# A change to a kernel

A Trainium2 kernel in raw Bass for eight cores. Each change is traced through the code before it is run; then its result is given, and at the end why.

## The inputs

From the reference program:

~~~python
D_MODEL = 1024
BATCH = 2
SEQ = 8192
DEPTH = 1
CHUNK = 64
MIX_WIDTH = D_MODEL
A_WIDTH = MIX_WIDTH // 2
B_WIDTH = MIX_WIDTH - A_WIDTH
GMLP_BLOCK = 128
A_HEADS = 4
A_HEAD_DIM = A_WIDTH // A_HEADS
CONV_WIDTH = 31
FFN_HIDDEN = ((8 * D_MODEL + 3 * 256 - 1) // (3 * 256)) * 256
IN_WIDTH = 2 * A_WIDTH + 2 * B_WIDTH
RMS_EPS = 1e-6
LN_EPS = 1e-5
def setup_inputs(seed: int = 0) -> dict:
    key = jax.random.key(seed)
    ks = jax.random.split(key, 20)
    f32 = jnp.float32
    d = D_MODEL
    inp = {}
    inp['x'] = jax.random.normal(ks[0], (BATCH, SEQ, d), f32)
    inp['norm1_g'] = 1.0 + 0.05 * jax.random.normal(ks[1], (d,), f32)
    inp['w_in'] = jax.random.normal(ks[2], (d, IN_WIDTH), f32) * d ** -0.5
    inp['gmlp_ln_g'] = 1.0 + 0.05 * jax.random.normal(ks[3], (A_WIDTH,), f32)
    inp['gmlp_ln_b'] = 0.02 * jax.random.normal(ks[4], (A_WIDTH,), f32)
    inp['gmlp_w_s'] = jax.random.normal(ks[5], (A_HEADS, GMLP_BLOCK, GMLP_BLOCK), f32) * GMLP_BLOCK ** -0.5
    inp['gmlp_b_s'] = 1.0 + 0.1 * jax.random.normal(ks[6], (A_HEADS, GMLP_BLOCK), f32)
    inp['conv_w'] = jax.random.normal(ks[7], (CONV_WIDTH, B_WIDTH), f32) * CONV_WIDTH ** -0.5
    inp['conv_b'] = 0.02 * jax.random.normal(ks[8], (B_WIDTH,), f32)
    inp['conv_ln_g'] = 1.0 + 0.05 * jax.random.normal(ks[9], (B_WIDTH,), f32)
    inp['conv_ln_b'] = 0.02 * jax.random.normal(ks[10], (B_WIDTH,), f32)
    inp['w_out'] = jax.random.normal(ks[11], (MIX_WIDTH, d), f32) * MIX_WIDTH ** -0.5
    inp['norm2_g'] = 1.0 + 0.05 * jax.random.normal(ks[12], (d,), f32)
    inp['w_gate'] = jax.random.normal(ks[13], (d, FFN_HIDDEN), f32) * d ** -0.5
    inp['w_up'] = jax.random.normal(ks[14], (d, FFN_HIDDEN), f32) * d ** -0.5
    inp['w_down'] = jax.random.normal(ks[15], (FFN_HIDDEN, d), f32) * FFN_HIDDEN ** -0.5
    inp['final_norm_g'] = 1.0 + 0.05 * jax.random.normal(ks[16], (d,), f32)
    return inp
~~~

## The kernel

This version passes the check below. Parts that the changes do not touch are left out, as marked.

~~~python
import numpy as np
from contextlib import ExitStack
import concourse.bass as bass
import concourse.mybir as mybir
from concourse.bass_utils import run_bass_kernel_spmd
F32 = mybir.dt.float32
BF16 = mybir.dt.bfloat16
AF = mybir.ActivationFunctionType
ALU = mybir.AluOpType
NCORES = 8
D = 1024
TOK = 2048
NT = TOK // 128
# ... lines 14 to 26 left out
HALO = 32
CW = 31
QUADS = 8
HSC = 540
RMS_EPS = 1e-6
LN_EPS = 1e-5
# ... lines 33 to 44 stand in the diff
def build_program():
    nc = bass.Bass("TRN2", target_bir_lowering=False)
    def din(name, shape, dt=F32):
        return nc.dram_tensor(name, list(shape), dt, kind="ExternalInput").ap()
    x_d = din("x", [TOK, D])
    xh_d = din("xh", [HALO, D])
    win_d = din("w_in", [128, 4 * 4096])
    wout_d = din("w_out", [8, 128, D])
    wg_d = din("w_gate", [128, FH * 8])
    wu_d = din("w_up", [128, FH * 8])
    wd_d = din("w_down", [128, FH // 128 * D])
# ... lines 56 to 58 left out
    wst_d = din("wst", [128, 512])
# ... lines 60 to 67 left out
    with ExitStack() as stack:
# ... lines 69 to 85 left out
        def sb(shape, dt):
            return place(region(int(np.prod(shape[1:])) * (4 if dt == F32 else 2)), shape, dt)
        def bank(i, n=512):
            return psall[:, i * 512:i * 512 + n]
        def bank16(i):
            return bank(i).bitcast(BF16)
        xres = sb([128, NT, D], F32)
        o_slot = [region(8192) for _ in range(2)]
        xsT = [place(o, [128, 8, 512], BF16) for o in o_slot]
# ... lines 95 to 101 stand in the diff
        hs = sb([128, 16, HSC], BF16)
        o_cw = region(8192)
        cw = place(o_cw, [128, 16 * QUADS, 32], BF16)
        cpk = sb([128, C_END], F32)
# ... lines 106 to 108 left out
        grow = sb([128, D], F32)
        stats = sb([128, 256], F32)
        o_xs = region(4096)
        xs = [place(o_xs + 2048 * i, [128, D], BF16) for i in range(2)]
        o_v = region(8192)
        vb = [place(o_v + 2048 * i, [128, 512], F32) for i in range(2)]
# ... lines 115 to 117 left out
        tmp = place(o_u + 4096, [128, 512], F32)
# ... lines 119 to 127 left out
        wstf = tmp.rearrange("p (h i) -> p h i", h=4)
        bsb = uT[0].rearrange("p (h i) -> p h i", h=4)
        ones = uT[1][:, 0:128]
        g1row = place(o_out, [128, D], F32)
        bsrow = place(o_out + 4096, [128, 512], F32)
        sigh = place(o_out + 8192, [128, 128], F32)
# ... lines 134 to 142 left out
        g3row = place(o_xs, [128, D], F32)
        ot = [place(o_out + 4096 * i, [128, D], F32) for i in range(4)]
        identf = cpk[:, C_ID:C_ID + 128]
        ss1, ss2, ss3 = stats[:, 0:17], stats[:, 17:33], stats[:, 33:49]
        r1, r2, r3 = stats[:, 49:66], stats[:, 66:82], stats[:, 82:98]
        mvv, mvc = stats[:, 98:130], stats[:, 130:162]
        rv, rc = stats[:, 162:178], stats[:, 178:194]
        bnv = [stats[:, 194 + 6 * i:200 + 6 * i] for i in range(2)]
        bnc = [stats[:, 206 + 6 * i:212 + 6 * i] for i in range(2)]
        eps = [stats[:, 218 + i:219 + i] for i in range(2)]
# ... lines 153 to 158 stand in the diff
        def dma_T(n):
            return s[f"d_T{n % 2}"], 16 * ((n - HALO_N - 1) // 2 + 1)
        def glu_of(g, k):
            return 4 * g + k
        def staging(m):
            if m in (2, 3):
                return hst2[m - 2], s[f"d_hst{m}"], 16
            return hst[m % 2], s[f"d_hst{m % 2}"], 16 * ((m - 4) // 2 + 2 if m >= 4 else 1)
        def load_count(p):
# ... lines 168 to 173 stand in the diff
        ZU_BANKS = [2, 3, 2, 3]
        F_BANKS = [4, 6, 4, 6]
        F3_BANKS = [0, 6, 0, 6]
        PG_BANKS, PU_BANKS = [2, 3], [4, 5]
        PD_BANKS = [6, 0]
        def sync_program(sp):
            def load_x_first(t):
                sp.dma_start(out=xres[:, t, :], in_=x_v[:, t, :]).then_inc(s[f"d_x{t}"], 16)
            sp.dma_start(out=g1row[0:1, :], in_=rows_d[0:1, 0:D]).then_inc(s["d_g1"], 16)
            load_x_first(0)
            sp.dma_start(out=cpk[:], in_=cpk_d).then_inc(s["d_cpk"], 16)
            load_x_first(1)
            sp.dma_start(out=bsrow[0:1, :], in_=bsb_d[0:1, :]).then_inc(s["d_bs"], 16)
# ... lines 187 to 193 stand in the diff
                m = glu_of(g, k)
                lo = HALO + 512 * g
                sp.wait_ge(s["v_glu"], m + 1)
                buf, done, _ = staging(m)
                sp.dma_start(out=h_d[128 * k:128 * k + 128, lo:lo + 512], in_=buf).then_inc(done, 16)
            def load_hs(g, hf):
                for k in (2 * hf, 2 * hf + 1):
                    _, done, value = staging(glu_of(g, k))
                    sp.wait_ge(done, value)
                if g == 0:
                    sp.wait_ge(s["d_hsth"], 16)
                else:
                    sp.wait_ge(s["p_cv"], 4 * (g - 1) + 2 * hf + 2)
                for sh in range(4):
                    lo = 512 * g + HALO - 28 - sh
                    sp.dma_start(out=hs[32 * sh:32 * sh + 32, 8 * hf:8 * hf + 8, :],
                                 in_=h_v[:, 8 * hf:8 * hf + 8, lo:lo + HSC]).then_inc(s[f"d_hs{hf}"], 16)
            def transpose_tile(n):
                sp.wait_ge(s["v_xs"], n + 1)
                if n <= NT:
                    g, j = (n - 1) // 4, (n - 1) % 4
                    out = xsT[g % 2]
                    if g >= 2:
                        sp.wait_ge(s["p_E1"], 4 * (g - 1))
                else:
                    g, j = (n - 1 - NT) // 4, (n - 1) % 4
                    out = hnT[g]
                    if g != 1:
                        sp.wait_ge(s["p_E1"], {0: 12, 2: 16, 3: 16}[g])
                    else:
# ... lines 224 to 238 stand in the diff
            transpose_tile(tile_of(6))
            transpose_tile(tile_of(7))
            load_hs(0, 0)
            load_hs(0, 1)
            for g in range(1, NG):
                if g == NG - 1:
                    sp.wait_ge(s["v_xs"], NT + 1)
                    sp.dma_start(out=grow[:], in_=rows_d[:, D:2 * D]).then_inc(s["d_g2"], 16)
                store_h(g, 0)
# ... lines 248 to 251 left out
                if g < NG - 1:
                    for k in range(4):
                        sp.wait_ge(s["a_sq1"], tile_of(4 * g + k) + 1)
# ... lines 255 to 278 left out
        def pool_program(gp):
            n_eps = [0]
            def rsqrt(out, var, e, done, npart=128):
# ... lines 282 to 285 left out
                gp.wait_ge(s["g_eps"], n_eps[0])
                gp.tensor_tensor(out=out, in0=eps[i][0:npart, :], in1=half[0:npart, :], op=ALU.pow).then_inc(s[done], 1)
            def x_rsqrt(n):
                npart = HALO if n == HALO_N else 128
                gp.wait_ge(s["a_sq1"], n + 1)
                rsqrt(r1[0:npart, n:n + 1], ss1[0:npart, n:n + 1], RMS_EPS, "g_r1", npart)
            def v_rsqrt(t):
                gp.wait_ge(s["v_vst"], t + 1)
                rsqrt(rv[:, t:t + 1], mvv[:, 2 * t + 1:2 * t + 2], LN_EPS, "g_rv")
            def c_rsqrt(t):
                gp.wait_ge(s["v_cst"], t + 1)
                rsqrt(rc[:, t:t + 1], mvc[:, 2 * t + 1:2 * t + 2], LN_EPS, "g_rc")
                gp.wait_ge(s["g_rc"], t + 1)
                gp.tensor_scalar(out=nc_[:, t:t + 1], in0=mvc[:, 2 * t:2 * t + 1], scalar1=rc[:, t:t + 1], scalar2=-1.0,
                                 op0=ALU.mult, op1=ALU.mult).then_inc(s["g_nc"], 1)
            def h_rsqrt(t):
                gp.wait_ge(s["a_sq2"], t + 1)
                rsqrt(r2[:, t:t + 1], ss2[:, t:t + 1], RMS_EPS, "g_r2")
# ... lines 304 to 318 stand in the diff
                    gp.wait_ge(s["p_gu"], 2 * NG * OFFS[p - 1])
                parts = ((0, HEAD, f"d_wa_{b}"), (HEAD, n, f"d_wb_{b}"))
                if p == 0:
                    parts = (parts[0], (HEAD, HEAD + 1, "d_wm"), (HEAD + 1, n, "d_wb_0"))
                for lo, hi, done in parts:
                    if p == 0 and lo == HEAD:
                        gp.wait_ge(s["d_hs1"], 64 * NG)
                    lo, hi = 1024 * lo, 1024 * hi
                    gp.dma_start(out=wgb[b][:, lo:hi], in_=wg_d[:, f0 + lo:f0 + hi]).then_inc(s[done], 16)
                    gp.dma_start(out=wub[b][:, lo:hi], in_=wu_d[:, f0 + lo:f0 + hi]).then_inc(s[done], 16)
            def load_down(p):
                b, n, f0 = p % 2, PORTIONS[p], OFFS[p] * 1024
# ... lines 331 to 352 stand in the diff
                if i == 1:
                    for hf in range(2):
                        gp.wait_ge(s[f"d_hs{hf}"], 64)
                    gp.dma_start(out=wout, in_=wout_d.rearrange("c p n -> p c n")).then_inc(s["d_wout"], 16)
# ... lines 357 to 362 left out
                else:
                    gp.wait_ge(s["p_zu"], 4 * NG)
# ... lines 365 to 370 left out
            gp.wait_ge(*dma_T(1 + NT + 9))
# ... lines 372 to 374 left out
            for n in range(2 * NT - 1, 2 * NT + 1):
                gp.wait_ge(*dma_T(n))
            for p in range(1, NP):
                load_gate_up(p)
# ... lines 379 to 385 stand in the diff
                for b in banks:
                    if b in held:
                        pe.wait_ge(*held[b])
            def transposes(n, b, npart=128):
                wait_bank(b)
                pe.wait_ge(s["v_xs"], n + 1)
                for dc in range(8):
                    ins = pe.transpose(out=bank16(b)[:, dc * 128:dc * 128 + npart],
                                       in_=xs[n % 2][0:npart, dc * 128:(dc + 1) * 128],
                                       identity=identb[0:npart, 0:npart])
                ins.then_inc(s["p_T"], 1)
# ... lines 397 to 420 stand in the diff
            def z_v(g, j):
                t, b = 4 * g + j, ZV_BANKS[j]
# ... lines 423 to 429 stand in the diff
            def spatial(g, h):
                b = SP_BANKS[h]
                wait_bank(b)
                pe.wait_ge(s["v_wst"], 2)
                for j in range(4):
                    pe.wait_ge(s["v_vn"], 4 * g + j + 1)
                    ins = pe.matmul(bank(b)[:, 128 * j:128 * j + 128], lhsT=vn[j][:, 128 * h:128 * h + 128],
                                    rhs=wsT[:, h, :], start=True, stop=True)
                ins.then_inc(s["p_sp"], 1)
                held[b] = (s["v_tmp"], 4 * g + h + 1)
            def z_u(g, h):
                b = ZU_BANKS[h]
# ... lines 442 to 448 stand in the diff
            def conv(g, k):
                b = k % 2
                wait_bank(b)
                pe.wait_ge(s["v_cw"], 1)
                pe.wait_ge(s[f"d_hs{k // 2}"], 64 * (g + 1))
                for q in range(QUADS):
                    for j in range(4):
                        ins = pe.matmul(bank(b)[32 * j:32 * j + 32, :], lhsT=cw[:, (4 * k + j) * QUADS + q, :],
                                        rhs=hs[:, 4 * k + j, 28 - 4 * q:28 - 4 * q + 512],
                                        start=(q == 0), stop=(q == QUADS - 1), tile_position=(0, 32 * j))
                ins.then_inc(s["p_cv"], 1)
                held[b] = (s["a_cT"], 4 * g + k + 1)
            def stage_E1(g):
                for ks in (range(3), range(3, 4)):
                    pe.wait_ge(s["a_cT"], 4 * g + ks[-1] + 1)
                    for j in range(4):
# ... lines 465 to 467 left out
                        for k in ks:
                            ins = pe.transpose(out=bank(b)[:, 128 * k:128 * k + 128],
# ... lines 470 to 473 left out
            def stage_E2(g):
                wait_bank(*E2_BANKS)
                for j in range(4):
                    pe.wait_ge(s["a_cn"], 4 * g + j + 1)
                    for k in range(4):
                        b, lo = E2_BANKS[k], 512 * (k % 2)
                        ins = pe.transpose(out=bank16(b)[:, lo + 128 * j:lo + 128 * j + 128],
# ... lines 481 to 484 left out
            def stage_F(g, j):
# ... lines 486 to 489 left out
                for hf in range(2):
                    for ec in (4, 5, 6, 7, 0, 1, 2, 3):
# ... lines 492 to 494 left out
                        ins = pe.matmul(bank(b + hf), lhsT=side[:, 128 * j:128 * j + 128],
# ... lines 496 to 498 left out
            def gate_up(ui, c):
# ... lines 500 to 508 left out
                for wt, bk, done in ((wgb[b], PG_BANKS[m % 2], "a_sl"), (wub[b], PU_BANKS[m % 2], "v_act")):
                    wait_bank(bk)
                    for dc in range(8):
                        ins = pe.matmul(bank(bk), lhsT=wt[:, 1024 * c + 128 * dc:1024 * c + 128 * dc + 128], rhs=hnT[g][:, dc, :],
# ... lines 513 to 515 left out
            def down(ui, j):
# ... lines 517 to 521 left out
                for hf in range(2):
                    for c in range(n):
                        ins = pe.matmul(bank(bk + hf), lhsT=actT[ui % 2][:, c, 128 * j:128 * j + 128],
# ... lines 525 to 527 left out
            def down_last(j):
                bk = PD_BANKS[j % 2]
                wait_bank(bk, bk + 1)
                for hf in range(2):
                    for i, (ui, c) in enumerate(LAST):
                        p = UNITS[ui][0]
                        if j == 0 and hf == 0:
                            pe.wait_ge(s[f"d_wd_{p % 2}"], 16 * load_count(p))
                            pe.wait_ge(s["v_act"], CHUNKS[ui] + c + 1)
                        ins = pe.matmul(bank(bk + hf), lhsT=actT[ui % 2][:, c, 128 * j:128 * j + 128],
                                        rhs=wdb[p % 2][:, 1024 * c + 512 * hf:1024 * c + 512 * hf + 512],
                                        start=(i == 0), stop=(i == len(LAST) - 1))
                    if j == 3 and hf == 0:
                        ins.then_inc(s["p_lh"], 1)
                ins.then_inc(s["p_dn"], 1)
                held[bk] = held[bk + 1] = (s["v_acc"], 4 * (NU - 2) + j + 1)
            pe.wait_ge(s["v_ones"], 1)
            pe.wait_ge(s["d_g1"], 16)
            for hf in range(2):
# ... lines 547 to 595 stand in the diff
                    for k in range(4):
                        conv(g, k)
                    stage_E1(g)
                    z_b(i, 1)
                    z_b(i, 2)
                    stage_E2(g)
                    z_b(i, 3)
# ... lines 603 to 631 left out
        def scalar_program(act):
# ... lines 633 to 639 left out
            def x_square(t):
                act.wait_ge(s[f"d_x{t % 4}"], 16 * (t // 4 + 1))
                n = tile_of(t)
                square(xres[:, t, :], 128, ss1[:, n:n + 1], "a_sq1", n + 1)
# ... lines 644 to 646 left out
            def y_square(t):
                if t < NT - 1:
                    act.wait_ge(s["v_acc"], FINAL + t + 1)
                    square(xres[:, t, :], 128, ss3[:, t:t + 1], "a_sq3", t + 1)
                else:
                    act.wait_ge(s["v_lh"], 1)
                    square(xres[:, t, 0:512], 128, ss3[:, t:t + 1], "a_sq3", t + 1)
                    act.wait_ge(s["v_acc"], FINAL + t + 1)
                    square(xres[:, t, 512:1024], 128, ss3h, "a_lh", 1)
            def evacuate(n, b, npart=128):
# ... lines 657 to 659 left out
                else:
                    out = xsT[0][:, :, 128 * n:128 * n + 128]
                act.copy(out=out, in_=bank16(b).rearrange("p (c t) -> p c t", c=8)[:, :, 0:npart]).then_inc(s["a_T"], 1)
            def gelu_v(t):
                act.wait_ge(s["p_zv"], t + 1)
                if t >= 2:
# ... lines 666 to 672 stand in the diff
                    act.wait_ge(s["v_ya"], 4 * g + h - 1)
                else:
                    act.wait_ge(s["v_bias"], 1)
                act.activation(out=uT[h % 2], in_=bank(ZU_BANKS[h]), func=AF.Gelu_apprx_tanh).then_inc(s["a_gu"], 1)
            def tanh(m, b):
                act.wait_ge(s["p_zb"], 2 * m + 1)
                if m >= 2:
                    act.wait_ge(s["v_glu"], m - 1)
                act.activation(out=sig[m % 2], in_=bank(b), func=AF.Tanh, scale=0.5).then_inc(s["a_th"], 1)
            def evacuate_conv(g, k):
                act.wait_ge(s["p_cv"], 4 * g + k + 1)
                act.activation(out=cT[g % 2][:, k, :], in_=bank(k % 2), func=AF.Identity,
                               bias=cpk[:, C_CB + k:C_CB + k + 1], scale=1.0).then_inc(s["a_cT"], 1)
            def c_normal(t):
# ... lines 687 to 694 left out
                act.activation(out=cn[j], in_=bank(E1_BANKS[j]), func=AF.Identity, scale=rc[:, t:t + 1],
                               bias=nc_[:, t:t + 1]).then_inc(s["a_cn"], 1)
            def silu_conv(g, k):
                lo = 512 * (k % 2)
# ... lines 699 to 701 left out
                act.activation(out=yTb[:, k, :], in_=bank16(E2_BANKS[k])[:, lo:lo + 512], func=AF.Silu,
                               scale=cpk[:, C_LG + k:C_LG + k + 1], bias=cpk[:, C_LB + k:C_LB + k + 1]).then_inc(s["a_si"], 1)
            def silu(ui, c):
                m = CHUNKS[ui] + c
                act.wait_ge(s["p_gu"], 2 * m + 1)
                if m >= 2:
                    act.wait_ge(s["v_act"], m - 1)
                act.activation(out=sl[m % 2], in_=bank(PG_BANKS[m % 2]), func=AF.Silu).then_inc(s["a_sl"], 1)
            act.wait_ge(s["v_ones"], 1)
# ... lines 711 to 718 stand in the diff
            evacuate(1, 1)
            x_square(3)
            evacuate(2, 0)
# ... lines 722 to 742 stand in the diff
                        evacuate_conv(g, k)
                    c_normal(4 * g)
                    tanh(glu_of(i, 1), ZB_BANKS[1][0])
# ... lines 746 to 748 left out
                    tanh(glu_of(i, 2), ZB_BANKS[2][0])
                    for k in range(4):
                        silu_conv(g, k)
# ... lines 752 to 757 stand in the diff
                    for j in range(4):
                        h_square(4 * g + j)
            g = NG - 1
# ... lines 761 to 776 left out
            for ui in range(2, NU):
                for c in range(PORTIONS[UNITS[ui][0]]):
                    silu(ui, c)
# ... lines 780 to 791 stand in the diff
            def step(ins):
                small[0] += 1
                ins.then_inc(s["v_small"], 1)
            def after_small():
                dve.wait_ge(s["v_small"], small[0])
            def scale_xs(n, src, rr, npart=128, row=grow):
                if n - 2 > HALO_N:
                    dve.wait_ge(*dma_T(n - 2))
                elif n >= 2:
                    dve.wait_ge(s["p_T"], n - 1)
                dve.scalar_tensor_tensor(out=xs[n % 2][0:npart, :], in0=src, scalar=rr, in1=row[0:npart, :], op0=ALU.mult,
                                         op1=ALU.mult).then_inc(s["v_xs"], 1)
# ... lines 804 to 810 stand in the diff
                scale_xs(1 + NT + t, xres[:, t, :], r2[:, t:t + 1])
            def glu(m, b):
                dve.wait_ge(s["a_th"], m + 1)
                dve.wait_ge(s["p_zb"], 2 * m + 2)
                if m >= 4:
                    _, done, value = staging(m)
                    dve.wait_ge(done, value - 16)
                dve.scalar_tensor_tensor(out=staging(m)[0], in0=sig[m % 2], scalar=1.0, in1=bank(b), op0=ALU.add,
                                         op1=ALU.mult).then_inc(s["v_glu"], 1)
            def v_stats(t):
                dve.wait_ge(s["a_gv"], t + 1)
# ... lines 822 to 856 left out
                dve.tensor_tensor(out=xres[:, t, :], in0=xres[:, t, :], in1=bank(b, 1024), op=ALU.add).then_inc(s["v_res"], 1)
            def multiply(ui, c):
# ... lines 859 to 863 left out
                dve.tensor_tensor(out=actT[ui % 2][:, c, :], in0=sl[m % 2], in1=bank(PU_BANKS[m % 2]),
                                  op=ALU.mult).then_inc(s["v_act"], 1)
            def accumulate(ui, j):
                t = 4 * UNITS[ui][1] + j
                dve.wait_ge(s["p_dn"], 4 * ui + j + 1)
                dve.tensor_tensor(out=xres[:, t, :], in0=xres[:, t, :], in1=bank(PD_BANKS[j % 2], 1024),
                                  op=ALU.add).then_inc(s["v_acc"], 1)
            def accumulate_last(j):
                t, bk = NT - 4 + j, PD_BANKS[j % 2]
                if j == 3:
                    dve.wait_ge(s["p_lh"], 1)
                    dve.tensor_tensor(out=xres[:, t, 0:512], in0=xres[:, t, 0:512], in1=bank(bk), op=ALU.add).then_inc(
                        s["v_lh"], 1)
                    dve.wait_ge(s["p_dn"], 4 * (NU - 2) + j + 1)
                    dve.tensor_tensor(out=xres[:, t, 512:1024], in0=xres[:, t, 512:1024], in1=bank(bk + 1),
                                      op=ALU.add).then_inc(s["v_acc"], 1)
                else:
                    dve.wait_ge(s["p_dn"], 4 * (NU - 2) + j + 1)
                    dve.tensor_tensor(out=xres[:, t, :], in0=xres[:, t, :], in1=bank(bk, 1024), op=ALU.add).then_inc(
# ... lines 883 to 899 stand in the diff
                    dve.wait_ge(s["d_g3"], 16)
                if t >= 4:
                    dve.wait_ge(s[f"d_y{t % 4}"], 16 * (t // 4))
                dve.scalar_tensor_tensor(out=ot[t % 4], in0=xres[:, t, :], scalar=r3[:, t:t + 1], in1=g3row[:],
                                         op0=ALU.mult, op1=ALU.mult).then_inc(s["v_out"], 1)
            dve.memset(ones, 1.0).then_inc(s["v_ones"], 1)
            dve.wait_ge(s["d_cpk"], 16)
# ... lines 907 to 919 stand in the diff
                v_stats(4 * i + 1)
# ... lines 921 to 942 stand in the diff
                    for h in range(4):
                        ins = dve.scalar_tensor_tensor(out=biasT[:, h, :], in0=bank(7)[:, 128 * h:128 * h + 128],
                                                       scalar=cpk[:, C_LNB + h:C_LNB + h + 1], in1=bsb[:, h, :],
                                                       op0=ALU.mult, op1=ALU.add)
# ... lines 947 to 953 stand in the diff
                    glu(glu_of(i, 0), ZB_BANKS[0][1])
                    for j in range(4):
                        c_stats(4 * g + j)
                    glu(glu_of(i, 1), ZB_BANKS[1][1])
                    if i + 1 == NG:
                        hn_tile(1)
                    glu(glu_of(i, 2), ZB_BANKS[2][1])
                    if i + 1 == NG:
                        hn_tile(2)
# ... lines 963 to 980 stand in the diff
                            xs_tile(4 * (i + 1) + j)
                        elif j < 2 and i + 1 == NG:
# ... lines 983 to 1034 left out
def kernel(x, norm1_g, w_in, gmlp_ln_g, gmlp_ln_b, gmlp_w_s, gmlp_b_s, conv_w, conv_b,
# ... lines 1036 to 1038 left out
    B, SEQ, _ = x.shape
    xf = x.reshape(B * SEQ, D)
    cores_per_batch = NCORES // B
    def row(v):
# ... lines 1043 to 1049 left out
    cpk = np.zeros((128, C_END), np.float32)
    cpk[:, C_LG:C_LG + 4] = cols(conv_ln_g)
    cpk[:, C_LB:C_LB + 4] = cols(conv_ln_b)
    cpk[:, C_CB:C_CB + 4] = cols(conv_b)
    cpk[:, C_GT:C_GT + 4] = cols(gmlp_ln_g)
    cpk[:, C_LNB:C_LNB + 4] = cols(gmlp_ln_b)
    cpk[:, C_CWQ:C_CWQ + 16 * QUADS] = cwq
    cpk[:, C_ID:C_ID + 128] = np.eye(128, dtype=np.float32)
    cpk[:, C_ID32:C_ID32 + 32] = np.tile(np.eye(32, dtype=np.float32), (4, 1))
    wst = np.ascontiguousarray(f(gmlp_w_s).transpose(2, 0, 1).reshape(128, 512))
    bsb = np.ascontiguousarray(row(gmlp_b_s))
    def by_rows(w, width):
# ... lines 1062 to 1070 stand in the diff
    for c in range(NCORES):
        r0 = c * TOK
        if c % cores_per_batch == 0:
            xh = np.zeros((HALO, D), np.float32)
        else:
            xh = np.ascontiguousarray(xf[r0 - HALO:r0])
        m = dict(shared)
        m["x"] = np.ascontiguousarray(xf[r0:r0 + TOK])
# ... lines 1079 to 1084 left out
~~~

## The check

Each version is built for the chip and then run in the instruction-level simulator with its race detector on. The run must end, and the outputs must be finite and agree with the reference within bounds. A version can fail by a data race, a semaphore race, a deadlock, NaN or inf, wrong values, a read of memory that it has not written, or a refusal by the build. The simulator fills memory that was never written with NaN and refuses most reads of bytes that still belong to an earlier tile.

## Change 1, to the kernel above

~~~diff
--- before.py
+++ after.py
@@ -33,12 +33,12 @@
 C_LG, C_LB, C_CB, C_GT, C_LNB, C_CWQ, C_ID, C_ID32 = 0, 4, 8, 12, 16, 20, 148, 276
 C_END = 308
 SEMS = (
-    "d_cpk", "d_g1", "d_xh", "d_x0", "d_x1", "d_x2", "d_x3", "d_wb0", "d_wb1", "d_wv0", "d_wv1", "d_wu", "d_wst", "d_bs", "d_wout",
+    "d_cpk", "d_g1", "d_xh", "d_x0", "d_x1", "d_x2", "d_x3", "d_wb0", "d_wb1", "d_wb2", "d_wb3", "d_wv0", "d_wv1", "d_wu", "d_wst", "d_bs", "d_wout",
     "d_g2", "d_g3", "d_wa_0", "d_wa_1", "d_wb_0", "d_wb_1", "d_wm", "d_wd_0", "d_wd_1", "d_hsth", "d_hst0", "d_hst1", "d_hst2", "d_hst3", "d_hs0", "d_hs1",
     "d_T0", "d_T1", "d_y0", "d_y1", "d_y2", "d_y3", "d_yh",
-    "a_warm", "a_bs", "a_sq1", "a_T", "a_gv", "a_gu", "a_th", "a_thh", "a_cT", "a_cn", "a_si", "a_sq2", "a_sl", "a_sq3", "a_lh", "a_oh",
+    "a_warm", "a_bs", "a_sq1", "a_T", "a_gv", "a_gu", "a_th", "a_thh", "a_cT", "a_cn", "a_si", "a_sq2", "a_sl", "a_sq3", "a_lh", "a_std",
     "v_small", "v_grow", "v_cw", "v_wst", "v_ones", "v_bias", "v_xs", "v_glu", "v_gluh", "v_vst", "v_vn", "v_tmp", "v_ya", "v_cst",
-    "v_res", "v_act", "v_acc", "v_lh", "v_og", "v_out",
+    "v_res", "v_act", "v_acc", "v_lh", "v_eps", "v_r3", "v_out",
     "p_T", "p_g", "p_bs", "p_rs", "p_zh", "p_zb", "p_zv", "p_sp", "p_zu", "p_cv", "p_E1", "p_E2", "p_F", "p_gu", "p_dn", "p_lh",
     "g_half", "g_eps", "g_r1", "g_rv", "g_rc", "g_nc", "g_r2", "g_r3",
 )
@@ -95,7 +95,9 @@
         cT = [place(o, [128, 4, 512], F32) for o in o_slot]
         o_win = region(32768)
         win_f = place(o_win, [128, 4 * 4096], BF16)
-        win = win_f.rearrange("p (q c n) -> p q c n", q=4, c=8)
+        win_b = win_f[:, 0:8192].rearrange("p (k c n) -> p k c n", k=4, c=8)
+        win_v = win_f[:, 8192:12288].rearrange("p (c n) -> p c n", c=8)
+        win_u = win_f[:, 12288:16384].rearrange("p (c n) -> p c n", c=8)
         o_wout = region(16384)
         wout_f = place(o_wout, [128, 8 * D], BF16)
         wout = wout_f.rearrange("p (c n) -> p c n", c=8)
@@ -153,6 +155,8 @@
         nc_ = stats[:, 224:240]
         half = stats[:, 220:221]
         ss3h = stats[:, 221:222]
+        ss3e = stats[:, 222:223]
+        std = stats[:, 223:224]
         HALO_N = 4
         def tile_of(t):
             return t if t < 4 else t + 1
@@ -168,6 +172,7 @@
             return p // 2 + 1
         ZB_BANKS = [(2, 3), (4, 5), (2, 3), (4, 5)]
         ZV_BANKS = [2, 3, 4, 5]
+        ZV0_BANKS = [6, 7, 0, 1]
         E1_BANKS = [6, 7, 0, 1]
         E2_BANKS = [6, 6, 7, 7]
         SP_BANKS = [0, 1, 0, 1]
@@ -187,7 +192,6 @@
             load_x_first(2)
             load_x_first(3)
             sp.dma_start(out=xh[0:HALO, :], in_=xh_d).then_inc(s["d_xh"], 16)
-            sp.dma_start(out=wstf[:], in_=wst_d.rearrange("p (h i) -> p h i", h=4)).then_inc(s["d_wst"], 16)
             def load_x(t):
                 sp.dma_start(out=xres[:, t, :], in_=x_v[:, t, :]).then_inc(s[f"d_x{t % 4}"], 16)
             def store_h(g, k):
@@ -224,15 +228,17 @@
                         sp.wait_ge(s["p_sp"], 16)
                 sp.dma_start_transpose(out=out[:, :, 128 * j:128 * j + 128], in_=xs[n % 2]).then_inc(s[f"d_T{n % 2}"], 16)
             sp.wait_ge(s["d_wb0"], 16)
+            sp.dma_start(out=wstf[:], in_=wst_d.rearrange("p (h i) -> p h i", h=4)).then_inc(s["d_wst"], 16)
+            store_h(0, 0)
+            store_h(0, 1)
+            sp.wait_ge(s["d_wb3"], 16)
             sp.wait_ge(s["a_sq1"], 4)
             for k in range(4):
                 load_x(4 + k)
-            store_h(0, 0)
-            store_h(0, 1)
+            store_h(0, 2)
             sp.wait_ge(s["v_gluh"], 1)
             sp.dma_start(out=h_d[:, 0:HALO].rearrange("(k c) t -> c k t", c=128),
                          in_=hsth.rearrange("p (k t) -> p k t", k=4)).then_inc(s["d_hsth"], 16)
-            store_h(0, 2)
             transpose_tile(tile_of(4))
             store_h(0, 3)
             transpose_tile(tile_of(5))
@@ -304,15 +310,6 @@
             def y_rsqrt(t):
                 gp.wait_ge(s["a_sq3"], t + 1)
                 rsqrt(r3[:, t:t + 1], ss3[:, t:t + 1], RMS_EPS, "g_r3")
-            def y_rsqrt_last():
-                gp.wait_ge(s["a_sq3"], NT)
-                gp.wait_ge(s["a_lh"], 1)
-                i = n_eps[0] % 2
-                gp.tensor_scalar(out=eps[i], in0=ss3[:, NT - 1:NT], scalar1=ss3h, scalar2=RMS_EPS, op0=ALU.add,
-                                 op1=ALU.add).then_inc(s["g_eps"], 1)
-                n_eps[0] += 1
-                gp.wait_ge(s["g_eps"], n_eps[0])
-                gp.tensor_tensor(out=r3[:, NT - 1:NT], in0=eps[i], in1=half, op=ALU.pow).then_inc(s["g_r3"], 1)
             def load_gate_up(p):
                 b, n, f0 = p % 2, PORTIONS[p], OFFS[p] * 1024
                 if p >= 2:
@@ -331,22 +328,23 @@
                 if p >= 2:
                     gp.wait_ge(s["p_dn"], 4 * NG * (p - 1))
                 gp.dma_start(out=wdb[b][:, 0:1024 * n], in_=wd_d[:, f0:f0 + 1024 * n]).then_inc(s[f"d_wd_{b}"], 16)
-            def load_win(q, lo, hi, done):
-                lo, hi = 4096 * q + lo, 4096 * q + hi
+            def load_win(lo, hi, done):
                 gp.dma_start(out=win_f[:, lo:hi], in_=win_d[:, lo:hi]).then_inc(s[done], 16)
             gp.memset(half, -0.5).then_inc(s["g_half"], 1)
             gp.wait_ge(s["g_half"], 1)
-            gp.wait_ge(s["d_x0"], 16)
-            load_win(0, 0, 2048, "d_wv0")
             x_rsqrt(0)
-            load_win(0, 2048, 4096, "d_wv1")
+            gp.wait_ge(s["d_x1"], 16)
+            load_win(0, 2048, "d_wb0")
             x_rsqrt(1)
-            load_win(1, 0, 4096, "d_wb0")
+            load_win(2048, 4096, "d_wb1")
             x_rsqrt(2)
-            load_win(2, 0, 4096, "d_wb1")
+            load_win(8192, 10240, "d_wv0")
             x_rsqrt(3)
-            load_win(3, 0, 4096, "d_wu")
+            load_win(10240, 12288, "d_wv1")
             x_rsqrt(4)
+            load_win(4096, 6144, "d_wb2")
+            load_win(6144, 8192, "d_wb3")
+            load_win(12288, 16384, "d_wu")
             for i in range(NG):
                 for j in range(4):
                     v_rsqrt(4 * i + j)
@@ -379,7 +377,6 @@
                 load_down(p)
             for t in range(NT - 1):
                 y_rsqrt(t)
-            y_rsqrt_last()
         def tensor_program(pe):
             held = {}
             def wait_bank(*banks):
@@ -397,24 +394,36 @@
                 held[b] = (s["a_T"], n + 1)
             def z_b(g, k):
                 m = glu_of(g, k)
-                pe.wait_ge(s[f"d_wb{k // 2}"], 16)
+                pe.wait_ge(s[f"d_wb{k}"], 16)
                 bg, ba = ZB_BANKS[k]
-                for b, c0 in ((bg, 256 + 128 * (k % 2)), (ba, 128 * (k % 2))):
+                for b, c0 in ((bg, 128), (ba, 0)):
                     wait_bank(b)
                     for dc in range(8):
-                        ins = pe.matmul(bank(b), lhsT=win[:, 1 + k // 2, dc, c0:c0 + 128], rhs=xsT[g % 2][:, dc, :],
+                        ins = pe.matmul(bank(b), lhsT=win_b[:, k, dc, c0:c0 + 128], rhs=xsT[g % 2][:, dc, :],
                                         start=(dc == 0), stop=(dc == 7))
                     ins.then_inc(s["p_zb"], 1)
                     held[b] = (s["v_glu"], m + 1)
+            def z_b_first():
+                pe.wait_ge(s["d_wb0"], 16)
+                bg, ba = ZB_BANKS[0]
+                wait_bank(bg, ba)
+                for hf in range(2):
+                    pe.wait_ge(s["a_T"], 2 * hf + 2)
+                    for b, c0 in ((bg, 128), (ba, 0)):
+                        for dc in range(8):
+                            ins = pe.matmul(bank(b)[:, 256 * hf:256 * hf + 256], lhsT=win_b[:, 0, dc, c0:c0 + 128],
+                                            rhs=xsT[0][:, dc, 256 * hf:256 * hf + 256], start=(dc == 0), stop=(dc == 7))
+                        if hf == 1:
+                            ins.then_inc(s["p_zb"], 1)
+                            held[b] = (s["v_glu"], 1)
             def z_halo():
                 wait_bank(6, 7)
                 pe.wait_ge(s["a_T"], HALO_N + 1)
-                pe.wait_ge(s["d_wb0"], 16)
-                pe.wait_ge(s["d_wb1"], 16)
                 for k in range(4):
-                    for b, c0 in ((6, 256 + 128 * (k % 2)), (7, 128 * (k % 2))):
+                    pe.wait_ge(s[f"d_wb{k}"], 16)
+                    for b, c0 in ((6, 128), (7, 0)):
                         for dc in range(8):
-                            ins = pe.matmul(bank(b)[:, HALO * k:HALO * k + HALO], lhsT=win[:, 1 + k // 2, dc, c0:c0 + 128],
+                            ins = pe.matmul(bank(b)[:, HALO * k:HALO * k + HALO], lhsT=win_b[:, k, dc, c0:c0 + 128],
                                             rhs=xsTh[:, dc, :], start=(dc == 0), stop=(dc == 7))
                 ins.then_inc(s["p_zh"], 1)
                 held[6] = held[7] = (s["v_gluh"], 1)
@@ -423,7 +432,7 @@
                 wait_bank(b)
                 pe.wait_ge(*dma_T(tile_of(t)))
                 for dc in range(8):
-                    ins = pe.matmul(bank(b), lhsT=xsT[g % 2][:, dc, 128 * j:128 * j + 128], rhs=win[:, 0, dc, :],
+                    ins = pe.matmul(bank(b), lhsT=xsT[g % 2][:, dc, 128 * j:128 * j + 128], rhs=win_v[:, dc, :],
                                     start=(dc == 0), stop=(dc == 7))
                 ins.then_inc(s["p_zv"], 1)
                 held[b] = (s["a_gv"], t + 1)
@@ -442,7 +451,7 @@
                 wait_bank(b)
                 pe.wait_ge(s["d_wu"], 16)
                 for dc in range(8):
-                    ins = pe.matmul(bank(b), lhsT=win[:, 3, dc, 128 * h:128 * h + 128], rhs=xsT[g % 2][:, dc, :],
+                    ins = pe.matmul(bank(b), lhsT=win_u[:, dc, 128 * h:128 * h + 128], rhs=xsT[g % 2][:, dc, :],
                                     start=(dc == 0), stop=(dc == 7))
                 ins.then_inc(s["p_zu"], 1)
                 held[b] = (s["a_gu"], 4 * g + h + 1)
@@ -547,49 +556,42 @@
                 ins = pe.matmul(bank(4 + hf), lhsT=ones[0:1, :], rhs=g1row[0:1, 512 * hf:512 * hf + 512], start=True, stop=True)
             ins.then_inc(s["p_g"], 1)
             held[4] = held[5] = (s["v_grow"], 1)
-            pe.wait_ge(s["d_bs"], 16)
-            pe.matmul(bank(6), lhsT=ones[0:1, :], rhs=bsrow[0:1, :], start=True, stop=True).then_inc(s["p_bs"], 1)
-            held[6] = (s["a_bs"], 1)
             pe.wait_ge(s["v_small"], 1)
             def z_v_half(j, hf):
-                b = ZV_BANKS[j]
+                b = ZV0_BANKS[j]
                 pe.wait_ge(s[f"d_wv{hf}"], 16)
                 if hf == 0:
                     wait_bank(b)
-                    pe.wait_ge(s["a_T"], j + 1)
                 for dc in range(4 * hf, 4 * hf + 4):
-                    ins = pe.matmul(bank(b), lhsT=xsT[0][:, dc, 128 * j:128 * j + 128], rhs=win[:, 0, dc, :],
+                    ins = pe.matmul(bank(b), lhsT=xsT[0][:, dc, 128 * j:128 * j + 128], rhs=win_v[:, dc, :],
                                     start=(dc == 0), stop=(dc == 7))
                 if hf == 1:
                     ins.then_inc(s["p_zv"], 1)
                     held[b] = (s["a_gv"], j + 1)
             transposes(0, 0)
             transposes(1, 1)
-            z_v_half(0, 0)
+            pe.wait_ge(s["d_bs"], 16)
+            pe.matmul(bank(6), lhsT=ones[0:1, :], rhs=bsrow[0:1, :], start=True, stop=True).then_inc(s["p_bs"], 1)
+            held[6] = (s["a_bs"], 1)
             transposes(2, 0)
-            z_v_half(1, 0)
             transposes(3, 1)
-            z_v_half(2, 0)
-            z_v_half(0, 1)
-            z_v_half(1, 1)
+            z_b_first()
             transposes(HALO_N, 0, HALO)
-            z_v_half(3, 0)
-            z_v_half(2, 1)
-            z_v_half(3, 1)
+            z_b(0, 1)
+            for hf in range(2):
+                for j in range(4):
+                    z_v_half(j, hf)
+            z_b(0, 2)
+            z_halo()
+            pe.wait_ge(s["v_ones"], 1)
+            pe.wait_ge(s["v_wst"], 2)
+            wait_bank(7)
+            pe.matmul(bank(7), lhsT=ones, rhs=tmp, start=True, stop=True).then_inc(s["p_rs"], 1)
+            held[7] = (s["v_bias"], 1)
+            z_b(0, 3)
             for i in range(NG):
                 g = i - 1
-                if i == 0:
-                    for k in range(4):
-                        if k == 2:
-                            z_halo()
-                        if k == 3:
-                            pe.wait_ge(s["v_ones"], 1)
-                            pe.wait_ge(s["v_wst"], 2)
-                            wait_bank(7)
-                            pe.matmul(bank(7), lhsT=ones, rhs=tmp, start=True, stop=True).then_inc(s["p_rs"], 1)
-                            held[7] = (s["v_bias"], 1)
-                        z_b(0, k)
-                else:
+                if i >= 1:
                     for j in range(4):
                         z_v(i, j)
                     z_b(i, 0)
@@ -666,7 +668,7 @@
                     act.wait_ge(s["v_vn"], t - 1)
                 else:
                     act.wait_ge(s["v_xs"], HALO_N + 1)
-                act.activation(out=vb[t % 2], in_=bank(ZV_BANKS[t % 4]), func=AF.Gelu_apprx_tanh).then_inc(s["a_gv"], 1)
+                act.activation(out=vb[t % 2], in_=bank((ZV0_BANKS if t < 4 else ZV_BANKS)[t % 4]), func=AF.Gelu_apprx_tanh).then_inc(s["a_gv"], 1)
             def gelu_u(g, h):
                 act.wait_ge(s["p_zu"], 4 * g + h + 1)
                 if 4 * g + h >= 2:
@@ -711,8 +713,6 @@
             act.activation(out=junk[:, 0:128], in_=ones, func=AF.Square, scale=1.0 / 32.0).then_inc(s["a_warm"], 1)
             last_square.append((s["a_warm"], 1))
             x_square(0)
-            act.wait_ge(s["p_bs"], 1)
-            act.copy(out=bsb, in_=bank(6).rearrange("p (h i) -> p h i", h=4)).then_inc(s["a_bs"], 1)
             x_square(1)
             evacuate(0, 0)
             x_square(2)
@@ -722,21 +722,24 @@
             act.wait_ge(s["d_xh"], 16)
             square(xh[0:HALO, :], HALO, ss1[0:HALO, HALO_N:HALO_N + 1], "a_sq1", HALO_N + 1)
             evacuate(3, 1)
+            act.wait_ge(s["p_bs"], 1)
+            act.copy(out=bsb, in_=bank(6).rearrange("p (h i) -> p h i", h=4)).then_inc(s["a_bs"], 1)
+            tanh(glu_of(0, 0), ZB_BANKS[0][0])
             evacuate(HALO_N, 0, HALO)
             act.wait_ge(s["d_cpk"], 16)
+            tanh(glu_of(0, 1), ZB_BANKS[1][0])
             for i in range(NG):
                 g = i - 1
                 for j in range(4):
                     gelu_v(4 * i + j)
                 if i == 0:
-                    for k in range(4):
-                        if k == 2:
-                            act.wait_ge(s["p_zh"], 1)
-                            act.activation(out=sigh, in_=bank(6, 128), func=AF.Tanh, scale=0.5).then_inc(s["a_thh"], 1)
-                        tanh(glu_of(0, k), ZB_BANKS[k][0])
-                        if k >= 2:
-                            x_square(2 * k)
-                            x_square(2 * k + 1)
+                    tanh(glu_of(0, 2), ZB_BANKS[2][0])
+                    act.wait_ge(s["p_zh"], 1)
+                    act.activation(out=sigh, in_=bank(6, 128), func=AF.Tanh, scale=0.5).then_inc(s["a_thh"], 1)
+                    x_square(4)
+                    tanh(glu_of(0, 3), ZB_BANKS[3][0])
+                    x_square(5)
+                    x_square(6)
                 else:
                     tanh(glu_of(i, 0), ZB_BANKS[0][0])
                     for k in range(4):
@@ -752,6 +755,8 @@
                     tanh(glu_of(i, 3), ZB_BANKS[3][0])
                 for h in range(4):
                     gelu_u(i, h)
+                    if i == 0 and h == 0:
+                        x_square(7)
                     if 1 <= i < NG - 1:
                         x_square(4 * (i + 1) + h)
                 if i >= 1:
@@ -780,12 +785,15 @@
                     if c < 4 and NU - 5 <= ui - 1 < NU - 2:
                         y_square(4 * (ui - 1 - NU + 5) + c)
             for j in range(4):
+                if j == 2:
+                    act.wait_ge(s["a_sq3"], 1)
+                    act.activation(out=std, in_=ss3[:, 0:1], func=AF.Sqrt, scale=1.0).then_inc(s["a_std"], 1)
                 y_square(NT - 4 + j)
-            act.wait_ge(s["v_og"], 1)
-            act.wait_ge(s["g_r3"], NT)
-            act.activation(out=ot[3][:, 512:1024], in_=ot[3][:, 512:1024], func=AF.Identity,
-                           scale=r3[:, NT - 1:NT]).then_inc(s["a_oh"], 1)
-            act.wait_ge(s["a_oh"], 1)
+            act.wait_ge(s["a_lh"], 1)
+            act.wait_ge(s["v_eps"], 1)
+            act.wait_ge(s["a_std"], 1)
+            act.activation(out=std, in_=ss3h, func=AF.Sqrt, scale=1.0, bias=ss3e).then_inc(s["a_std"], 1)
+            act.wait_ge(s["v_out"], NT + 1)
             act.dma_start(out=y_v[:, NT - 1, 512:1024], in_=ot[3][:, 512:1024]).then_inc(s["d_yh"], 16)
         def vector_program(dve):
             small = [0]
@@ -804,7 +812,7 @@
             def xs_tile(t):
                 n = tile_of(t)
                 dve.wait_ge(s["g_r1"], n + 1)
-                scale_xs(n, xres[:, t, :], r1[:, n:n + 1], row=bank(4, 1024) if t < 2 else grow)
+                scale_xs(n, xres[:, t, :], r1[:, n:n + 1], row=bank(4, 1024) if t == 0 else grow)
             def hn_tile(t):
                 dve.wait_ge(s["g_r2"], t + 1)
                 dve.wait_ge(s["d_g2"], 16)
@@ -883,17 +891,19 @@
                         s["v_acc"], 1)
             def output_last():
                 t = NT - 1
-                dve.wait_ge(s["d_y3"], 16 * (t // 4))
+                dve.wait_ge(s["a_sq3"], NT)
+                dve.tensor_scalar(out=ss3e, in0=ss3[:, t:t + 1], scalar1=RMS_EPS, scalar2=1.0, op0=ALU.add,
+                                  op1=ALU.mult).then_inc(s["v_eps"], 1)
+                output(NT - 2)
+                dve.wait_ge(s["a_std"], 2)
+                dve.reciprocal(out=r3[:, t:t + 1], in_=std).then_inc(s["v_r3"], 1)
+                dve.wait_ge(s["v_r3"], 1)
                 dve.wait_ge(s["v_lh"], 1)
                 dve.wait_ge(s["v_acc"], FINAL + NT)
-                for hf in (1, 0):
-                    dve.tensor_tensor(out=ot[3][:, 512 * hf:512 * hf + 512], in0=xres[:, t, 512 * hf:512 * hf + 512],
-                                      in1=g3row[:, 512 * hf:512 * hf + 512], op=ALU.mult).then_inc(s["v_og"], 1)
-                output(NT - 2)
-                dve.wait_ge(s["g_r3"], NT)
-                dve.wait_ge(s["v_og"], 2)
-                dve.tensor_scalar(out=ot[3][:, 0:512], in0=ot[3][:, 0:512], scalar1=r3[:, t:t + 1], scalar2=1.0,
-                                  op0=ALU.mult, op1=ALU.mult).then_inc(s["v_out"], 1)
+                dve.wait_ge(s["d_y3"], 16 * (t // 4))
+                for lo in (0, 512):
+                    dve.scalar_tensor_tensor(out=ot[3][:, lo:lo + 512], in0=xres[:, t, lo:lo + 512], scalar=r3[:, t:t + 1],
+                                             in1=g3row[:, lo:lo + 512], op0=ALU.mult, op1=ALU.mult).then_inc(s["v_out"], 1)
             def output(t):
                 dve.wait_ge(s["g_r3"], t + 1)
                 if t == 0:
@@ -907,13 +917,19 @@
             step(dve.tensor_copy(out=identb[:], in_=identf))
             dve.wait_ge(s["p_g"], 1)
             xs_tile(0)
-            xs_tile(1)
             dve.tensor_copy(out=grow[:], in_=bank(4, 1024)).then_inc(s["v_grow"], 1)
             dve.wait_ge(s["v_grow"], 1)
+            xs_tile(1)
             xs_tile(2)
             xs_tile(3)
             dve.wait_ge(s["g_r1"], HALO_N + 1)
             scale_xs(HALO_N, xh[0:HALO, :], r1[0:HALO, HALO_N:HALO_N + 1], HALO)
+            id_b = cpk[:, C_ID32:C_ID32 + 32].unsqueeze(1).broadcast_to([128, 16 * QUADS, 32])
+            cw_b = cpk[:, C_CWQ:C_CWQ + 16 * QUADS].unsqueeze(2).broadcast_to([128, 16 * QUADS, 32])
+            dve.scalar_tensor_tensor(out=cw[:], in0=cw_b, scalar=0.5, in1=id_b, op0=ALU.mult, op1=ALU.mult).then_inc(
+                s["v_cw"], 1)
+            glu(glu_of(0, 0), ZB_BANKS[0][1])
+            glu(glu_of(0, 1), ZB_BANKS[1][1])
             for i in range(NG):
                 g = i - 1
                 v_stats(4 * i)
@@ -921,22 +937,19 @@
                 v_normal(4 * i)
                 v_stats(4 * i + 2)
                 v_normal(4 * i + 1)
-                if i == 0:
-                    glu(glu_of(0, 0), ZB_BANKS[0][1])
                 v_stats(4 * i + 3)
                 v_normal(4 * i + 2)
                 v_normal(4 * i + 3)
                 if i == 0:
-                    glu(glu_of(0, 1), ZB_BANKS[1][1])
                     dve.wait_ge(s["d_wst"], 16)
                     dve.memset(wstf[64:128, :, 0:64], 0.0).then_inc(s["v_wst"], 1)
                     dve.wait_ge(s["v_wst"], 1)
                     dve.tensor_copy(out=wsT[:], in_=wstf).then_inc(s["v_wst"], 1)
+                    glu(glu_of(0, 2), ZB_BANKS[2][1])
                     dve.wait_ge(s["a_thh"], 1)
                     dve.wait_ge(s["p_zh"], 1)
                     dve.scalar_tensor_tensor(out=hsth, in0=sigh, scalar=1.0, in1=bank(7, 128), op0=ALU.add,
                                              op1=ALU.mult).then_inc(s["v_gluh"], 1)
-                    glu(glu_of(0, 2), ZB_BANKS[2][1])
                     dve.wait_ge(s["v_wst"], 2)
                     dve.wait_ge(s["p_rs"], 1)
                     dve.wait_ge(s["a_bs"], 1)
@@ -947,7 +960,6 @@
                     ins.then_inc(s["v_bias"], 1)
                     xs_tile(4)
                     glu(glu_of(0, 3), ZB_BANKS[3][1])
-                    xs_tile(5)
                 else:
                     if i + 1 == NG:
                         hn_tile(0)
@@ -963,18 +975,16 @@
                     glu(glu_of(i, 3), ZB_BANKS[3][1])
                 for h in range(4):
                     gate_u(i, h)
-                    if i == 0 and h < 2:
-                        xs_tile(6 + h)
+                    if i == 0 and h == 0:
+                        xs_tile(5)
+                    elif i == 0 and h == 1:
+                        xs_tile(6)
+                        xs_tile(7)
                     elif h % 2 == 1 and 1 <= i < NG - 1:
                         xs_tile(4 * (i + 1) + h // 2)
                     elif h == 1 and i == NG - 1:
                         hn_tile(3)
-                if i == 0:
-                    id_b = cpk[:, C_ID32:C_ID32 + 32].unsqueeze(1).broadcast_to([128, 16 * QUADS, 32])
-                    cw_b = cpk[:, C_CWQ:C_CWQ + 16 * QUADS].unsqueeze(2).broadcast_to([128, 16 * QUADS, 32])
-                    dve.scalar_tensor_tensor(out=cw[:], in0=cw_b, scalar=0.5, in1=id_b, op0=ALU.mult, op1=ALU.mult).then_inc(
-                        s["v_cw"], 1)
-                else:
+                if i >= 1:
                     for j in range(4):
                         residual(4 * g + j)
                         if j >= 2 and i + 1 < NG:
@@ -1062,9 +1072,10 @@
         w = f(w).reshape(-1, 128, w.shape[1] // width, width)
         return np.ascontiguousarray(w.transpose(1, 2, 0, 3)).reshape(128, -1)
     wi = f(w_in)
-    wi = np.concatenate([wi[:, 512:1024], wi[:, 1024:1280], wi[:, 1536:1792], wi[:, 1280:1536], wi[:, 1792:2048],
-                         wi[:, 0:512]], axis=1)
-    shared = {"w_in": by_rows(wi, 512), "w_out": f(w_out).reshape(8, 128, D), "w_gate": by_rows(w_gate, 128),
+    glu = [wi[:, c:c + 128] for k in range(4) for c in (1024 + 128 * k, 1536 + 128 * k)]
+    wi = np.concatenate([by_rows(np.concatenate(glu, axis=1), 256), by_rows(wi[:, 512:1024], 512),
+                         by_rows(wi[:, 0:512], 512)], axis=1)
+    shared = {"w_in": wi, "w_out": f(w_out).reshape(8, 128, D), "w_gate": by_rows(w_gate, 128),
               "w_up": by_rows(w_up, 128), "w_down": by_rows(w_down, D),
               "rows": rows, "cpk": cpk, "wst": wst, "bsb": bsb}
     in_maps = []
~~~

### Trace

1. The diff, in its order.
 - SEMS: adds `d_wb2`, `d_wb3`, `a_std`, `v_eps`, `v_r3`; drops `a_oh`, `v_og`.
 - Views: `win` becomes `win_b`, `win_v`, `win_u` over `win_f`. Stats columns 222 and 223 become `ss3e` and `std`. `ZV0_BANKS = [6, 7, 0, 1]` is new.
 - SP: the `wstf` load follows `d_wb0`; the stores of h parts 0 and 1 precede `load_x(4..7)`, which now also waits on `d_wb3`; `store_h(0, 2)` precedes the halo store.
 - Pool: `y_rsqrt_last` is gone; the loads of `win_f` are re-cut and reordered; a wait on `d_x1` replaces that on `d_x0`.
 - PE: new `z_b` indices, `z_b_first`, `z_halo`, `z_v_half`, and a new order for group 0.
 - ACT: group 0 reordered; `gelu_v` picks its bank; two Sqrt activations at the tail.
 - DVE: `xs_tile(1)` reads `grow`; `cw` is built early; glu calls move; `output_last` is rewritten.
 - Host: `w_in` is packed differently.

2. Do packing and views agree? `by_rows(..., 256)` gives [128, 4, 8, 256], 8192 columns per partition. Block k holds columns 1024+128k in its first 128 and 1536+128k in its next 128. `win_b[:, k, dc, c0:c0 + 128]` takes c0=0 for `ba` and 128 for `bg`, the same value and gate columns as before. Loads: 0–2048 is k=0, 2048–4096 is k=1, 4096–6144 and 6144–8192 are k=2 and 3. `win_v` is 8192–12288; its first 2048 columns are dc 0–3, matching `d_wv0` and `hf == 0`. `win_u` is 12288–16384. Each range is loaded once under the semaphore its reader waits on.

3. Does `z_b_first` keep its sums? Bank 2 columns 0–255 are accumulated over dc 0–7, then bank 3 columns 0–255, then both again for 256–511. The second `start=True` on bank 2 clears bits over the whole bank, as the Trainium skill's PSUM page says, but not data, and the first half's group has already ended. No open group is broken. `a_T` 2 covers tiles 0 and 1, `a_T` 4 tiles 2 and 3. `p_zb` becomes 1 after bank 2 and 2 after bank 3; `tanh` waits for 1 and `glu` for 2. Correct.

4. `z_v_half` lost its `a_T` wait. PE has already passed `pe.wait_ge(s["a_T"], 2 * hf + 2)` with hf=1, that is 4, which covers all of `xsT[0]`. The same closes `z_b(0, 1)`.

5. PSUM banks in group 0. Bank 6: the bs matmul sets `held[6] = (a_bs, 1)`; `z_v_half(0, 0)` waits for it, then holds on `a_gv` 1; `z_halo` waits `a_gv` 1 and 2 for banks 6 and 7, then holds both on `v_gluh`; the row-sum matmul into 7 waits `v_gluh`. That increment follows `a_thh`, so bank 6 has been read as well. Bank 0: the halo transposes wait `a_T` 3 and hold on `a_T` 5, which z_v j=2 waits for. Bank 1 is held on `a_T` 4. Banks 4 and 5 are held on `v_grow`; `xs_tile(0)` reads them before the DVE copy that increments it, and `xs_tile(1)` no longer reads them. `z_b(0, 2)` waits `v_glu` 1, `z_b(0, 3)` `v_glu` 2. `gelu_v` uses ZV0 for t 0–3, so banks match.

6. Can group 0 deadlock? ACT does evacuate 3, copy bs, tanh 0, evacuate halo, tanh 1. PE does bs, transposes 2 and 3, `z_b_first`, halo transposes, `z_b(0, 1)`, z_v. Tanh 0 needs `p_zb` 1, which needs only `a_T` 4 and `d_wb0`. The halo needs `v_xs` 5, which DVE produces before its first glu. Z_v waits `a_bs`, issued before tanh 0. No cycle here.
 Next: DVE `glu(0, 2)` needs tanh 2, after the four `gelu_v`; `gelu_v(2)` needs `v_vn` 1, which DVE gives after its first two glus. Hsth needs `p_zh` and `a_thh`; both precede ACT's `x_square(4)`. That square needs `d_x0` at 32; SP issues it after `v_glu` 2, `d_wb3` and `a_sq1` 4. Pool issues `d_wb3` after `x_rsqrt(4)`, whose square is early on ACT. SP's `store_h(0, 2)` needs `v_glu` 3, independent of SP's later work.

7. The next tiles. `xs_tile(4)` is n=5, slot 1, waits `p_T` 4. `xs_tile(5)` is n=6, waits `p_T` 5, the halo. `xs_tile(6)` is n=7 and waits `dma_T(5)`, which is `d_T1` 16; `xs_tile(7)` waits `dma_T(6)`, `d_T0` 16. SP issues tile 4's transpose, `store_h(0, 3)` at `v_glu` 4, then tile 5's. DVE runs `glu(0, 3)` before `xs_tile(5)`, and tile 6 needs only tile 4's transpose. `x_square(7)` is after `gelu_u(0, 0)`, and `xs_tile(7)` after `gate_u(0, 1)`, which needs `gelu_u(0, 1)` anyway. The Pool lines issuing `x_rsqrt(5..8)` are left out; `a_sq1` still counts in n order.

8. Is `gp.wait_ge(s["d_x1"], 16)` ambiguous? The next `d_x1` increment is from `load_x(5)`, behind `d_wb3`, itself behind this Pool wait. Ordered.

9. `grow`: the copy increments `v_grow`, DVE waits for 1, then `xs_tile(1)` reads. The Trainium skill's vector page names a semaphore among the cures for such a read, and it is there.

10. Early `cw` build and `glu(0, 2)` before the halo. `cpk` is waited for on DVE. `wsT` and `wstf` still come after `d_wst`. The places of `xsTh`, `hst2`, `hsth` and anything else over `o_cw` are left out; a buffer sharing `o_cw` or `sigh` cannot be checked from the printed lines. `vb` waits for `v_xs` 5 as before.

11. `ones` and `bsb` share `uT`. `gelu_u(0, 0)` waits `v_bias`, which follows `p_rs` and DVE's read of `bsb`. Closed.

12. The tail. Pool now gives `g_r3` up to 15; the waits for NT=16 on ACT and DVE are both removed. DVE waits `a_sq3` 16 (first half's sum), writes `ss3e = ss3 + eps`, increments `v_eps`. `output(14)` needs `g_r3` 15 and advances `v_out` to 15. ACT warms Sqrt with `ss3[:, 0:1]`, after `a_sq3` 1, into `std`; `a_std` is 1. After `a_lh`, `v_eps` and `a_std` 1 it writes sqrt(ss3h + ss3e); `a_std` is 2. DVE waits 2, takes the reciprocal, waits `v_r3`, and multiplies both halves. The value is the right 1/sqrt(mean + eps), assuming `square`'s left-out scale is the one used by the warm line, 1/32. Columns 222 and 223 lie between `ss3h` at 221 and `nc_` at 224: free among printed names.
 Could ACT's last squares wait on DVE's wait? `a_sq3` 16 needs `v_lh`, given by `accumulate_last(3)`. The old `output_last` waited on `v_lh` and `v_acc` FINAL+NT from its own queue, so those precede it. No cycle.

13. The final stores. `v_out` reaches 16 with columns 0–511 and 17 with 512–1023. ACT waits NT+1 = 17 before its DMA. SP's store is left out, but `v_out` 16 denoted the first half before, and still does. `d_y3` 48 is waited before either write to `ot[3]`.

14. Operand legality: Sqrt with a [128, 1] bias, DVE reciprocal in SBUF and `tensor_scalar` immediates are ordinary. The stt operands all start at partition 0, so no quadrant hazard. Three more semaphores stay below the 256 on the core, of which some are reserved.

15. Weighing. No fault follows from the printed lines. The riskiest new access is the reuse of banks 6, 7, 0 and 1 by z_v in group 0, closed by `wait_bank` with `a_bs`, `a_T` and then `a_gv`. What remains is possible buffer sharing in the unprinted placements, touched by the earlier `cw` write. The forecast is a pass.

Verdict before the run: it passes the check (chance of passing: 82 in 100).

### Result

The version passed the check. It also gave the right result on a Trainium2 chip.

## Why change 1 passed

A near version deadlocked:

~~~text
DeadlockException: Deadlock detected!
simulate(): machine quiescent with 5 timeline(s) still parked — deadlock:
  Core 0: SP is stuck at I-7342 (EventSemaphore, just before kernel.py:281): v_out (Sem178) is 15 and must be >= 16. Everything found on this core that adds to it has run; DVE I-6697 (TensorScalarPtr, kernel.py:911) is the last in program order.
  Core 0: DVE is stuck at I-7359 (EventSemaphore, just after kernel.py:911): barrier_Pool_Activation_PE_DVE_SP_release (Sem97) is 0 and must be >= 1. PL I-7364 (EventSemaphore) would add 4, but comes 1 instruction after I-7363, where PL is stuck.
[cut]
~~~

From that version to this one (the hunks that bear on the fault; 2 others are left out):

~~~diff
--- before.py
+++ after.py
@@ -896,19 +892,17 @@
             def output_last():
                 t = NT - 1
-                dve.wait_ge(s["d_y3"], 16 * (t // 4))
                 dve.wait_ge(s["a_sq3"], NT)
                 dve.tensor_scalar(out=ss3e, in0=ss3[:, t:t + 1], scalar1=RMS_EPS, scalar2=1.0, op0=ALU.add,
                                   op1=ALU.mult).then_inc(s["v_eps"], 1)
-                dve.wait_ge(s["v_lh"], 1)
-                dve.wait_ge(s["v_acc"], FINAL + NT)
-                for hf in (1, 0):
-                    dve.tensor_tensor(out=ot[3][:, 512 * hf:512 * hf + 512], in0=xres[:, t, 512 * hf:512 * hf + 512],
-                                      in1=g3row[:, 512 * hf:512 * hf + 512], op=ALU.mult).then_inc(s["v_og"], 1)
+                output(NT - 2)
                 dve.wait_ge(s["a_std"], 2)
                 dve.reciprocal(out=r3[:, t:t + 1], in_=std).then_inc(s["v_r3"], 1)
                 dve.wait_ge(s["v_r3"], 1)
-                dve.wait_ge(s["v_og"], 2)
-                dve.tensor_scalar(out=ot[3][:, 0:512], in0=ot[3][:, 0:512], scalar1=r3[:, t:t + 1], scalar2=1.0,
-                                  op0=ALU.mult, op1=ALU.mult).then_inc(s["v_out"], 1)
+                dve.wait_ge(s["v_lh"], 1)
+                dve.wait_ge(s["v_acc"], FINAL + NT)
+                dve.wait_ge(s["d_y3"], 16 * (t // 4))
+                for lo in (0, 512):
+                    dve.scalar_tensor_tensor(out=ot[3][:, lo:lo + 512], in0=xres[:, t, lo:lo + 512], scalar=r3[:, t:t + 1],
+                                             in1=g3row[:, lo:lo + 512], op0=ALU.mult, op1=ALU.mult).then_inc(s["v_out"], 1)
             def output(t):
                 dve.wait_ge(s["g_r3"], t + 1)
~~~

The easiest place to break was the count of `v_out` at the end. `output_last` was rewritten around `output(NT - 2)`, which computes tile 14, and every later wait on `v_out` assumes that call. The line that keeps it right is `output(NT - 2)` itself: it takes `v_out` to 15, then the `for lo in (0, 512)` loop adds 16 and 17. ACT's `act.wait_ge(s["v_out"], NT + 1)` asks for 17, which the second half's instruction supplies.

The near version's `output_last` had no such call. Its only `v_out` increment was the closing `dve.tensor_scalar`, so tile 14 was never produced. The message fits: `v_out` is 15 and must be 16, everything that adds to it has run, and the last is DVE's TensorScalarPtr. Fourteen outputs (tiles 0 to 13, whose call sites are left out) plus that one make 15. SP's wait for 16 could never be met. DVE had then reached the end barrier, where it is reported stuck.

The rule comes from code and message: every count waited for must be supplied by an issued increment. In the kernel before change 1 the same `output(NT - 2)` line stood in `output_last`. A chip run of the near version: not run.

The trace in hindsight. Steps 12 and 13 decided it: step 12 counts "advances v_out to 15", then both halves; step 13 matches ACT's 17. Recounted, `d_y3` is 16 * (15 // 4) = 48, and the semaphores are five added, two dropped. Step 15 names the PSUM banks as riskiest, while the near version broke in the `v_out` count, which the trace had already closed.

Left-out lines: step 7 (the Pool's `x_rsqrt` calls, `gate_u`), step 10 (what shares `o_cw`), step 12 (`square`'s scale), step 13 (SP's store). The result settles the open doubts for both simulator and chip run: placements did no visible harm, and the scale gave right values.

To carry over. When a tail routine that both computes a tile and counts it is rewritten, recount each semaphore it feeds up to the last value waited for, and check that every call the old routine made is still there.
